# A change to a kernel

A Trainium2 kernel in Tile. Each change is traced through the code before it is run; then its result is given, and at the end why.

## The inputs

From the reference program:

~~~python
D_MODEL = 2048
BATCH = 1
SEQ = 256
DEPTH = 2
HEAD_DIM = 128
ROPE_THETA = 500000.0
ROPE_DIM = HEAD_DIM // 4
N_MEM = 256
X_HEADS = 4
MOBA_HEADS = 8
MOBA_BLOCK = 256
MOBA_TOPK = 3
MOBA_QCHUNK = 32
NSA_HEADS = 8
NSA_GROUPS = 2
NSA_CMP_LEN = 32
NSA_CMP_STRIDE = 16
NSA_SEL_LEN = 64
NSA_TOPK = 16
NSA_WINDOW = 512
NSA_QCHUNK = 64
WIN_QBLOCK = 128
RET_HEADS = 8
RET_DK = 256
RET_DV = 512
RET_CHUNK = 128
RET_THETA = 10000.0
D_FF = 5632
CONV_WIDTH = 3
N_EVEN = (DEPTH + 1) // 2
N_ODD = DEPTH // 2
RMS_EPS = 1e-6
NEG = -1e30
FORCE = 1e9
AB_SIZES = (MOBA_HEADS * HEAD_DIM,) * 3 + (NSA_HEADS * HEAD_DIM,) + (NSA_GROUPS * HEAD_DIM,) * 6 + (NSA_HEADS * 3,)
AB_COLS = sum(AB_SIZES)
C_SIZES = (RET_HEADS * RET_DK,) * 2 + (RET_HEADS * RET_DV,) * 2
C_COLS = sum(C_SIZES)
kernel_name = 'hybrid_moba_nsa_retention_convffn'
~~~

The reference program's inputs, by name, type and shape:

~~~text
x: float32 [1, 256, 2048]
mem: float32 [1, 256, 2048]
positions: int32 [1, 256]
norm_mix: float32 [2, 2048]
norm_cross: float32 [2, 2048]
norm_ffn: float32 [2, 2048]
norm_mem: float32 [2048]
norm_final: float32 [2048]
w_in_ab: float32 [1, 2048, 5656]
cmp_pe_k: float32 [1, 32, 128]
cmp_w1_k: float32 [1, 4096, 128]
cmp_w2_k: float32 [1, 128, 128]
cmp_pe_v: float32 [1, 32, 128]
cmp_w1_v: float32 [1, 4096, 128]
cmp_w2_v: float32 [1, 128, 128]
w_out_ab: float32 [1, 2048, 2048]
w_in_c: float32 [1, 2048, 12288]
ret_gn: float32 [1, 8, 512]
w_out_c: float32 [1, 4096, 2048]
w_q_x: float32 [2, 2048, 512]
w_kv_x: float32 [2, 2048, 1024]
w_o_x: float32 [2, 512, 2048]
w_up: float32 [2, 2048, 11264]
conv_w: float32 [2, 3, 11264]
conv_b: float32 [2, 11264]
w_down: float32 [2, 5632, 2048]
~~~

## The kernel

This version passes the check below.

~~~python
from contextlib import ExitStack
from collections import deque
from itertools import chain
import numpy as np
import concourse.bass as bass
import concourse.tile as tile
from concourse import mybir
from concourse._compat import with_exitstack
from concourse.masks import make_identity
F32 = mybir.dt.float32
F32R = mybir.dt.float32r
BF16 = mybir.dt.bfloat16
I32 = mybir.dt.int32
AF = mybir.ActivationFunctionType
ALU = mybir.AluOpType
AX = mybir.AxisListType
P = 128
S = 256
D = 2048
ND = D // P
EPS = 1e-6
NEG = -1e30
D_FF = 5632
NFF = D_FF // P
RET_HEADS = 8
FFN_CHUNKS = (6, 6, 8, 8, 8, 8)
MAGIC = 12582912.0
PI_IN = 3.1415925
def pieces(value, n, bits, top):
    out, rest, q = [], float(value), float(top)
    for _ in range(n):
        p = np.floor(rest / q) * q
        out.append(float(p))
        rest -= p
        q /= 2.0**bits
    out.append(float(np.float32(rest)))
    return out
@with_exitstack
def hybrid_kernel(ctx: ExitStack, tc: tile.TileContext, a, out):
    nc = tc.nc
    pe, act, dve, pool = nc.tensor, nc.scalar, nc.vector, nc.gpsimd
    sb = ctx.enter_context(tc.tile_pool(name="sb", bufs=1))
    ps = ctx.enter_context(tc.tile_pool(name="ps", bufs=1, space=bass.MemoryType.PSUM))
    count = [0]
    def new(shape, dt=F32, tag=None, bufs=1):
        count[0] += 1
        name = f"t{count[0]}"
        return sb.tile(shape, dt, name=name, tag=tag or name, bufs=bufs)
    def work(shape=(P, S), tag="w", bufs=12):
        return new(list(shape), F32, tag, bufs)
    def long():
        return new([P, 512], F32, "long", 9)
    def small(n):
        return new([P, n], F32, "small", 12)
    def acc_tile():
        count[0] += 1
        return ps.tile([P, 2, 512], F32, name=f"acc{count[0]}", tag="acc", bufs=2)
    def bank():
        count[0] += 1
        return ps.tile([P, 512], F32, name=f"bank{count[0]}", tag="bank", bufs=4)
    def slab_tile():
        return new([P, 2 * S], F32R, "xs", 32)
    ident = new([P, P])
    make_identity(nc, ident)
    ones = new([P, P])
    pool.memset(ones, 1.0)
    eps = new([P, 1])
    pool.memset(eps, EPS)
    ident_bf = new([P, P], BF16)
    def raw_tile():
        return new([P, 1024], F32, "raw", 4)
    class Tokens:
        def __init__(self, name, squares):
            self.src, self.parts, self.sq = a[name][0], {}, None
            if squares:
                self.sq = small(8)
        def load(self, i):
            for t in range(2):
                p = self.parts[t, i] = long()
                nc.sync.dma_start(p, self.src[t * P : (t + 1) * P, i * 512 : (i + 1) * 512])
        def slab(self, s):
            b = bank()
            for t in range(2):
                pe.transpose(b[:, t * P : (t + 1) * P], self.parts[t, s // 4][:, s % 4 * P : (s % 4 + 1) * P], ident)
            return b[:, 0:S]
        def squares(self, i):
            for t in range(2):
                junk = new([P, 512], F32, "p", 7)
                c = 4 * t + i
                act.activation(junk, self.parts[t, i], AF.Square, accum_out=self.sq[:, c : c + 1])
        def rms(self):
            v = small(2)
            dve.tensor_reduce(v, self.sq.rearrange("p (t i) -> p t i", t=2), axis=AX.X, op=ALU.add)
            return rsqrt_of(v, D)
    gains = {}
    def load_gains(key, srcs, eng=pool):
        n = sum(r for _, r in srcs)
        rows = work((P, P))
        r0 = 0
        for ap, r in srcs:
            eng.dma_start(rows[r0 : r0 + r, :], ap)
            r0 += r
        b = bank()
        pe.transpose(b[:, 0:n], rows[0:n, :], ident[0:n, 0:n])
        gains[key] = new([P, n])
        dve.tensor_copy(gains[key], b[:, 0:n])
    def per_slab(ap):
        return ap.rearrange("(s p) -> s p", p=P)
    class Norm:
        def __init__(self):
            self.acc = None
        def add(self, h):
            if self.acc is None:
                self.acc = new([P, S], F32, "nacc", 2)
                act.activation(self.acc, h, AF.Square)
            else:
                sq = work()
                act.activation(sq, h, AF.Square)
                dve.tensor_add(self.acc, self.acc, sq)
        def row(self):
            self.c = rsqrt_col(self.acc, D)
            self.r = new([P, S], F32, "rstd", 2)
            act.activation(self.r, on_rows(self.c), AF.Copy)
            return self.r
    def rsqrt_col(sums, n):
        b = bank()
        for t in range(2):
            pe.matmul(b[:, t : t + 1], sums[:, t * P : (t + 1) * P], ones[:, 0:1], start=True, stop=True)
        return rsqrt_of(b[:, 0:2], n)
    def rsqrt_of(sums, n):
        v = small(2)
        dve.tensor_scalar(v, sums, 1.0 / n, EPS, op0=ALU.mult, op1=ALU.add)
        i = new([P, 2], I32, "smalli", 4)
        dve.tensor_scalar(i, v.bitcast(I32), 1, None, op0=ALU.logical_shift_right)
        r = new([P, 2], I32, "rcol", 4)
        dve.tensor_scalar(r, i, -1.0, 1597463007.0, op0=ALU.mult, op1=ALU.add)
        r = r.bitcast(F32)
        dve.tensor_scalar_mul(v, v, -0.5)
        for _ in range(3):
            q = small(2)
            dve.tensor_mul(q, r, r)
            dve.tensor_mul(q, q, v)
            dve.scalar_tensor_tensor(r, q, 1.5, r, op0=ALU.add, op1=ALU.mult)
        return r
    def on_rows(col):
        b = bank()
        for t in range(2):
            pe.matmul(b[:, t * P : (t + 1) * P], col[:, t : t + 1].to_broadcast([P, P]), ident, start=True, stop=True)
        return b[:, 0:S]
    def xhat_hi(x, h, gcol):
        act.activation(x[:, 0:S], h, AF.Copy, scale=gcol)
    def xhat_lo(x, h, gcol):
        dve.scalar_tensor_tensor(x[:, S:], h, gcol, x[:, 0:S].bitcast(F32), op0=ALU.mult, op1=ALU.subtract)
    def xhat(h, gcol):
        x = slab_tile()
        xhat_hi(x, h, gcol)
        xhat_lo(x, h, gcol)
        return x
    def split(src):
        x = slab_tile()
        act.activation(x[:, 0:S], src, AF.Copy)
        dve.tensor_sub(x[:, S:], src, x[:, 0:S].bitcast(F32))
        return x
    def weights(w, s0, ns, c0, ncol):
        per = 1024 // ncol
        for r0 in range(0, ns, per):
            m = min(per, ns - r0)
            raw, hi, lo = raw_tile(), new([P, 1024], F32R, "whi", 4), new([P, 1024], F32R, "wlo", 4)
            row = (s0 + r0) * P
            nc.sync.dma_start(raw[:, 0 : m * ncol].rearrange("p (s c) -> p s c", c=ncol),
                              w[row : row + m * P, c0 : c0 + ncol].rearrange("(s p) c -> p s c", p=P))
            act.activation(hi[:, 0 : m * ncol], raw[:, 0 : m * ncol], AF.Copy)
            dve.tensor_sub(lo[:, 0 : m * ncol], raw[:, 0 : m * ncol], hi[:, 0 : m * ncol].bitcast(F32))
            for i in range(m):
                yield hi[:, i * ncol : (i + 1) * ncol], lo[:, i * ncol : (i + 1) * ncol]
    def product_b(w, xs, c0, evac, s0=0, n=2):
        run(product_b_steps(weights(w, s0, len(xs), c0, 2 * P), xs, evac), n=n)
    side = deque()
    def pump(n=2):
        for g in [side[i] for i in range(min(n, len(side)))]:
            if next(g, run) is run:
                side.remove(g)
    def run(*gens, n=2):
        gens = list(gens)
        while gens:
            for g in list(gens):
                if next(g, run) is run:
                    gens.remove(g)
                pump(n)
    def product_b_steps(ws, xs, evac, step=4, n=None):
        acc = acc_tile()
        n = n or len(xs)
        for k in range(n):
            hi, lo = next(ws)
            x = xs[k]
            for j in range(2):
                def hh(stop):
                    pe.matmul(acc[:, j, :], hi[:, j * P : (j + 1) * P], x, start=(k == 0), stop=stop)
                def lh():
                    pe.matmul(acc[:, j, 0:S], lo[:, j * P : (j + 1) * P], x[:, 0:S], start=False, stop=False)
                if k == n - 1:
                    lh()
                    hh(True)
                else:
                    hh(False)
                    lh()
            if k % step == step - 1 and k < n - 1:
                yield
        for j in range(2):
            evac(j, acc[:, j, :])
    def product_n(w, xs, c0, evac):
        b = bank()
        n = len(xs)
        ws = list(weights(w, 0, n, c0, 2 * P))
        for j in range(2):
            o, c = b[:, j * S : (j + 1) * S], slice(j * P, (j + 1) * P)
            for k, (hi, lo) in enumerate(ws):
                xh, xl = xs[k][:, 0:S], xs[k][:, S:]
                pe.matmul(o, hi[:, c], xh, start=(k == 0), stop=False)
                pe.matmul(o, hi[:, c], xl, start=False, stop=False)
                pe.matmul(o, lo[:, c], xh, start=False, stop=(k == n - 1))
        for j in range(2):
            evac(j, b[:, j * S : (j + 1) * S])
    def product_a(w, xs, c0, ncol, evac, n=2):
        run(product_a_steps(w, xs, c0, ncol, evac), n=n)
    def product_a_steps(w, xs, c0, ncol, evac):
        ws = weights(w, 0, len(xs), c0, ncol)
        acc = acc_tile()
        n = len(xs)
        for k in range(n):
            hi, lo = next(ws)
            for t in range(2):
                o = acc[:, t, 0:ncol]
                xh = xs[k][:, t * P : (t + 1) * P]
                xl = xs[k][:, S + t * P : S + (t + 1) * P]
                pe.matmul(o, xh, hi, start=(k == 0), stop=False)
                pe.matmul(o, xh, lo, start=False, stop=False)
                pe.matmul(o, xl, hi, start=False, stop=(k == n - 1))
            if (k + 1) % max(1, 1024 // ncol) == 0 and k < n - 1:
                yield
        for t in range(2):
            evac(t, acc[:, t, 0:ncol])
    def halves(acc):
        t = work()
        act.activation(t, acc[:, S:], AF.Copy)
        u = work()
        dve.tensor_add(u, acc[:, 0:S], t)
        return u
    def into(dst, acc, row):
        dve.tensor_mul(dst, halves(acc), row)
    hT = [new([P, S]) for _ in range(ND)]
    def feed(norm, xs, g):
        def f(s):
            xs.append(xhat(hT[s], g[:, s : s + 1]))
            norm.add(hT[s])
        return f
    x_in = Tokens("x", True)
    xs_mix = []
    held = [[], []]
    parts = [weights(a["w_in_ab"][0], 0, ND, 4096 + 256 * i, 256) for i in range(2)]
    ready = [deque(), deque()]
    first = [product_b_steps(iter(ready[i].popleft, None), xs_mix, lambda j, acc, i=i: held[i].append(halves(acc)), n=ND)
             for i in range(2)]
    engines = {mybir.EngineType.Activation, mybir.EngineType.DVE, mybir.EngineType.PE}
    with tc.manual_schedule(engines=engines):
        load_gains("mix", [(a["norm_mix"].rearrange("l (s p) -> (l s) p", p=P), 32)], nc.sync)
        for i in range(5):
            if i < 4:
                x_in.load(i)
                quad = range(4 * i, 4 * i + 4)
                for s in quad:
                    dve.tensor_copy(hT[s], x_in.slab(s))
                for s in quad:
                    xs_mix.append(slab_tile())
                    xhat_hi(xs_mix[s], hT[s], gains["mix"][:, s : s + 1])
                for s in quad:
                    xhat_lo(xs_mix[s], hT[s], gains["mix"][:, s : s + 1])
            if i > 0:
                for g in first:
                    next(g, None)
            if i < 4:
                for w, r in zip(parts, ready):
                    r.extend(next(w) for _ in range(4))
                x_in.squares(i)
        col = x_in.rms()
        row = new([P, S], F32, "rstd", 2)
        act.activation(row, on_rows(col), AF.Copy)
        kcv = [long().rearrange("p (g n) -> p g n", g=2) for _ in range(2)]
        for i in range(2):
            for j in range(2):
                dve.tensor_mul(kcv[i][:, j, :], held[i][j], row)
        load_gains("cross", [(a["norm_cross"].rearrange("l (s p) -> (l s) p", p=P), 32), (per_slab(a["norm_mem"]), 16)])
        load_gains("ffn", [(a["norm_ffn"].rearrange("l (s p) -> (l s) p", p=P), 32), (per_slab(a["norm_final"]), 16)])
        load_gains("misc", [(a["ret_gn"][0].rearrange("h (s p) -> (h s) p", p=P), 32), (a["cmp_pe_k"][0], 32),
                            (a["cmp_pe_v"][0], 32)])
        misc = gains["misc"]
        tri_f = work((P, P))
        pool.dma_start(tri_f, a["c_tri"])
        tri = new([P, P], BF16)
        dve.tensor_copy(tri, tri_f)
        dve.tensor_copy(ident_bf, ident)
        cmask = new([P, 2, 16])
        pool.dma_start(cmask, a["c_cmask"])
        conv = []
        for l in range(2):
            cp = new([P, 4, 88])
            for i in range(4):
                r = work((P, P))
                src = a["conv_w"][l, i] if i < 3 else a["conv_b"][l]
                pool.dma_start(r[0:88, :], src.rearrange("(j p) -> j p", p=P))
                b = bank()
                pe.transpose(b[:, 0:88], r[0:88, :], ident[0:88, 0:88])
                dve.tensor_copy(cp[:, i, :], b[:, 0:88])
            conv.append(cp)
    posi = new([P, S], I32, "w", 12)
    pool.dma_start(posi, a["positions"][0].partition_broadcast(P))
    posf = work()
    dve.tensor_copy(posf, posi)
    cst = new([P, 4])
    pool.dma_start(cst, a["c_cols"])
    ang = new([P, 512], F32, "p", 7)
    dve.tensor_scalar_mul(ang[:, 0:S], posf, cst[:, 0:1])
    dve.tensor_scalar_mul(ang[:, S:], posf, cst[:, 1:2])
    def reduce(x, period, parts):
        k = new([P, 512], F32, "p", 7)
        dve.tensor_scalar(k, x, 1.0 / period, MAGIC, op0=ALU.mult, op1=ALU.add)
        dve.tensor_scalar(k, k, MAGIC, None, op0=ALU.subtract)
        for c in parts:
            dve.scalar_tensor_tensor(x, k, -c, x, op0=ALU.mult, op1=ALU.add)
    two_pi = 2.0 * np.pi
    reduce(ang, two_pi * 4096, pieces(two_pi * 4096, 6, 7, 256.0))
    reduce(ang, two_pi, pieces(two_pi, 4, 7, 2.0**-4))
    ang_c = new([P, 512], F32, "p", 7)
    dve.tensor_scalar(ang_c, ang, np.pi / 2, -two_pi, op0=ALU.is_gt, op1=ALU.mult)
    dve.scalar_tensor_tensor(ang_c, ang, np.pi / 2, ang_c, op0=ALU.add, op1=ALU.add)
    sin_l, cos_l = [], []
    for src, dst in ((ang, sin_l), (ang_c, cos_l)):
        dve.tensor_scalar(src, src, PI_IN, -PI_IN, op0=ALU.min, op1=ALU.max)
        for half in (1, 0):
            t = new([P, S]) if half == 0 else new([P, S], F32, "k", 12)
            act.activation(t, src[:, half * S : half * S + S], AF.Sin)
            dst.append(t)
    def softmax(s, spans, scale=1.0, gate=None):
        p = new([P, 512], F32, "p", 7)
        nm, sm, r = small(2), small(2), small(2)
        for t, (c0, c1) in enumerate(spans):
            dve.tensor_reduce(nm[:, t : t + 1], s[:, c0:c1], axis=AX.X, op=ALU.max, negate=True)
        if scale != 1.0:
            dve.tensor_scalar_mul(nm, nm, scale)
        for t, (c0, c1) in enumerate(spans):
            act.activation(p[:, c0:c1], s[:, c0:c1], AF.Exp, bias=nm[:, t : t + 1], scale=scale,
                           accum_out=sm[:, t : t + 1])
        dve.reciprocal(r, sm)
        if gate is not None:
            dve.tensor_mul(r, r, gate)
        for t, (c0, c1) in enumerate(spans):
            dve.tensor_scalar_mul(p[:, c0:c1], p[:, c0:c1], r[:, t : t + 1])
        return p
    def transposed(p, blocks, width):
        b = bank()
        for i, (t, kb) in enumerate(blocks):
            c = t * width + kb * P
            pe.transpose(b[:, i * P : (i + 1) * P], p[:, c : c + P], ident)
        n = len(blocks) * P
        pt = new([P, 512], F32, "p", 7)
        act.activation(pt[:, 0:n], b[:, 0:n], AF.Copy)
        return pt
    CAUSAL = ((0, P), (P, 3 * P))
    def causal(q, k, gate=None):
        s = bank()
        pe.matmul(s[:, 0:P], q[:, 0:P], k[:, 0:P], start=True, stop=False)
        pe.matmul(s[:, 0:P], ident_bf, tri, start=False, stop=True)
        pe.matmul(s[:, P : 3 * P], q[:, P:], k, start=True, stop=False)
        pe.matmul(s[:, 2 * P : 3 * P], ident_bf, tri, start=False, stop=True)
        return softmax(s, CAUSAL, 1.0, gate)
    def causal_t(p):
        return transposed(p, [(0, 0), (0, 1), (0, 2)], 0)
    def pv(o, v, pt, c0, first=True, last=True):
        pe.matmul(o[:, 0:S], v[0][:, c0 : c0 + P], pt[:, 0:S], start=first, stop=False)
        pe.matmul(o[:, P:S], v[1][:, c0 : c0 + P], pt[:, S : 3 * P], start=False, stop=last)
    mem_rms = []
    def cross(l, xs, norm, head_done):
        row = norm.row()
        region = ExitStack()
        region.enter_context(tc.manual_schedule(engines={mybir.EngineType.PE}))
        scale = P**-0.5
        qt, kt = [], []
        def ev_q(j, acc):
            q = new([P, S], F32, "k", 12)
            into(q, acc, row)
            qt.append(q)
        mem = Tokens("mem", not mem_rms)
        xm = []
        def mem_steps():
            for i in range(4):
                mem.load(i)
            for i in range(4):
                for s in range(4 * i, 4 * i + 4):
                    xm.append(xhat(mem.slab(s), gains["cross"][:, 32 + s : 33 + s]))
                if not mem_rms:
                    mem.squares(i)
                yield
        side.append(mem_steps())
        product_b(a["w_q_x"][l], xs, 0, ev_q)
        product_b(a["w_q_x"][l], xs, 2 * P, ev_q)
        if not mem_rms:
            c, r = new([P, 2]), new([P, S])
            dve.tensor_copy(c, mem.rms())
            act.activation(r, on_rows(c), AF.Copy)
            mem_rms.extend((r, c))
        r_mem, c_mem = mem_rms
        def ev_k(j, acc):
            k = new([P, S], F32, "k", 12)
            into(k, acc, r_mem)
            kt.append(k)
        os, vs = [None] * 4, {}
        def head(h):
            yield
            s = bank()
            for t in range(2):
                pe.matmul(s[:, t * S : (t + 1) * S], qt[h][:, t * P : (t + 1) * P], kt[h], start=True, stop=True)
            p = softmax(s, ((0, S), (S, 2 * S)), scale)
            yield
            pt = transposed(p, [(t, kb) for kb in range(2) for t in range(2)], S)
            while h // 2 not in vs:
                yield
            v, c = vs[h // 2], h % 2 * P
            o = bank()
            for kb in range(2):
                pe.matmul(o[:, 0:S], v[:, kb, c : c + P], pt[:, kb * S : (kb + 1) * S], start=(kb == 0), stop=(kb == 1))
            os[h] = split(o[:, 0:S])
        for blk in range(2):
            product_b(a["w_kv_x"][l], xm, blk * 2 * P, ev_k, n=4)
            side.extend(head(2 * blk + i) for i in range(2))
        for blk in range(2):
            v = long().rearrange("p (t c) -> p t c", t=2)
            product_a(a["w_kv_x"][l], xm, 512 + blk * 2 * P, 2 * P,
                      lambda t, acc: act.activation(v[:, t, :], acc, AF.Copy, scale=c_mem[:, t : t + 1]), n=4)
            vs[blk] = v
        while side:
            pump(4)
        region.close()
        for blk in range(ND // 2):
            product_n(a["w_o_x"][l], os, blk * 2 * P, residual(2 * blk, head_done))
    def residual(s0, done=None):
        def ev(j, acc):
            h = hT[s0 + j]
            dve.tensor_add(h, h, acc[:, 0:S])
            if acc.shape[-1] > S:
                dve.tensor_add(h, h, acc[:, S:])
            if done is not None:
                done(s0 + j)
        return ev
    def out_product(w, xs, s0, done=None):
        for blk in range(ND // 2):
            product_b(w, xs, blk * 2 * P, residual(2 * blk, done), s0=s0)
    def mixer_ab(xs, row, col, kcv):
        w = a["w_in_ab"][0]
        scale = P**-0.5
        cos_k, cos_q, row_q = new([P, S], F32, "tabs", 3), new([P, S], F32, "tabs", 3), new([P, S], F32, "tabs", 3)
        sin_k = new([32, S])
        dve.tensor_copy(cos_k, row)
        dve.tensor_mul(cos_k[0:32, :], row[0:32, :], cos_l[0][0:32, :])
        dve.tensor_scalar_mul(cos_q, cos_k, scale)
        dve.tensor_scalar_mul(row_q, row, scale)
        dve.scalar_tensor_tensor(sin_k, sin_l[0][0:32, :], cst[0:32, 2:3], row[0:32, :], op0=ALU.mult, op1=ALU.mult)
        swap = [(i + 16) % 32 for i in range(32)]
        def rotated(dst, u, isq):
            m = work()
            dve.stream_shuffle(m[0:32, :], u[0:32, :], swap)
            dve.tensor_mul(dst, u, cos_q if isq else cos_k)
            dve.scalar_tensor_tensor(m[0:32, :], m[0:32, :], scale if isq else 1.0, sin_k, op0=ALU.mult, op1=ALU.mult)
            dve.tensor_add(dst[0:32, :], dst[0:32, :], m[0:32, :])
        def block(c0, ev):
            product_b(w, xs, c0, ev)
        def compress(i, kind, t, done):
            es = []
            v = t.rearrange("p g (n l) -> p l g n", l=16)
            for f in range(2):
                pe_t = misc[:, 32 + 32 * i + 16 * f : 48 + 32 * i + 16 * f]
                e = long()[:, 0:480].rearrange("p (l g n) -> p l g n", l=16, g=2)
                for g in range(2):
                    dve.tensor_add(e[:, :, g, :], v[:, :, g, f : f + 15], pe_t.unsqueeze(2).to_broadcast([P, 16, 15]))
                es.append(e)
            hp = bank()
            w1 = a["cmp_w1_" + kind][0].rearrange("(l d) j -> d l j", d=P)
            w2 = new([P, P], F32, "cmp_w2", 1)
            nc.sync.dma_start(w2, a["cmp_w2_" + kind][0])
            for f in range(4):
                r = raw_tile().rearrange("p (l j) -> p l j", j=P)
                nc.sync.dma_start(r, w1[:, 8 * f : 8 * f + 8, :])
                yield
                for li in range(8):
                    ll = 8 * f + li
                    pe.matmul(hp[:, 0:30], r[:, li, :], es[f // 2][:, ll % 16].rearrange("p g n -> p (g n)"),
                              start=(ll == 0), stop=(ll == 31))
            ex = small(32)
            act.activation(ex[:, 0:30], hp[:, 0:30], AF.Exp, scale=-1.0)
            dve.tensor_scalar_add(ex[:, 0:30], ex[:, 0:30], 1.0)
            dve.reciprocal(ex[:, 0:30], ex[:, 0:30])
            yield
            if kind == "k":
                hs = small(32)
                dve.tensor_mul(hs[:, 0:30], hp[:, 0:30], ex[:, 0:30])
                b = bank()
                pe.matmul(b[:, 0:30], w2, hs[:, 0:30], start=True, stop=True)
                kc = new([P, 2, 15])
                dve.tensor_copy(kc.rearrange("p g n -> p (g n)"), b[:, 0:30])
                done.append(kc)
            else:
                vcs = []
                for g in range(2):
                    hs = new([P, 4, 32], F32, "cmp_hs", 1)
                    pool.memset(hs, 0.0)
                    for r in range(4):
                        dve.tensor_mul(hs[:, r, 0:15], hp[:, 15 * g : 15 * g + 15], ex[:, 15 * g : 15 * g + 15])
                    b = bank()
                    pe.matmul(b[:, 0:P], hs.rearrange("p r n -> p (r n)"), w2, start=True, stop=True)
                    vc = new([P, P])
                    dve.tensor_copy(vc, b[:, 0:P])
                    vcs.append(vc)
                done.append(vcs)
        vs = long().rearrange("p (t c) -> p t c", t=2)
        vw = long().rearrange("p (t c) -> p t c", t=2)
        ks = [long().rearrange("p (g n) -> p g n", g=2) for _ in range(2)]
        gate = new([P, 2, 24])
        def ev_w(t, acc):
            act.activation(vw[:, t, :], acc[:, 0:256], AF.Copy, scale=col[:, t : t + 1])
            dve.tensor_scalar(gate[:, t, :], acc[:, 256:280], col[:, t : t + 1], -1.0, op0=ALU.mult, op1=ALU.mult)
        comp = []
        side.append(compress(0, "k", kcv[0], comp))
        product_a(w, xs, 4864, 256, lambda t, acc: act.activation(vs[:, t, :], acc, AF.Copy, scale=col[:, t : t + 1]))
        product_a(w, xs, 5376, 280, ev_w)
        act.activation(gate, gate, AF.Exp)
        dve.tensor_scalar_add(gate, gate, 1.0)
        dve.reciprocal(gate, gate)
        side.append(compress(1, "v", kcv[1], comp))
        block(4608, lambda j, acc: rotated(ks[0][:, j, :], halves(acc), False))
        block(5120, lambda j, acc: rotated(ks[1][:, j, :], halves(acc), False))
        while side:
            pump()
        kc, vc = comp
        gate_v = gate.rearrange("p t (h c) -> p t h c", c=3)
        def nsa_queries(g, blk, qr, qu):
            def ev(j, acc):
                u = halves(acc)
                q0 = new([P, S], F32, "k", 12)
                dve.tensor_mul(q0, u, row_q)
                q1 = new([P, S], F32, "k", 12)
                rotated(q1, u, True)
                qu.append(q0)
                qr.append(q1)
            block(3072 + (2 * g + blk) * 2 * P, ev)
        def nsa_group(g, qr, qu):
            yield
            sc = bank()
            scv = sc[:, 0:128].rearrange("p (t r n) -> p t r n", t=2, r=4)
            for t in range(2):
                for r in range(4):
                    pe.matmul(scv[:, t, r, 0:15], qu[r][:, t * P : (t + 1) * P], kc[:, g, :], start=True, stop=True)
            e = work((P, 2, 4, 16))
            pcp = work((P, 2, 4, 32))
            pool.memset(pcp, 0.0)
            for t in range(2):
                dve.tensor_add(e[:, t, :, 0:15], scv[:, t, :, 0:15],
                               cmask[:, t, 0:15].unsqueeze(1).to_broadcast([P, 4, 15]))
            mx = small(8)
            mxv = mx.rearrange("p (t r) -> p t r", t=2)
            dve.tensor_reduce(mxv, e[:, :, :, 0:15], axis=AX.X, op=ALU.max)
            dve.tensor_scalar_max(mx, mx, -1e29)
            for t in range(2):
                dve.tensor_sub(e[:, t, :, 0:15], e[:, t, :, 0:15],
                               mxv[:, t, :].unsqueeze(2).to_broadcast([P, 4, 15]))
            act.activation(e[:, :, :, 0:15], e[:, :, :, 0:15], AF.Exp)
            sm = small(8)
            smv = sm.rearrange("p (t r) -> p t r", t=2)
            dve.tensor_reduce(smv, e[:, :, :, 0:15], axis=AX.X, op=ALU.add)
            dve.tensor_scalar_max(sm, sm, 1e-30)
            dve.reciprocal(sm, sm)
            dve.tensor_mul(smv, smv, gate_v[:, :, 4 * g : 4 * g + 4, 0])
            for t in range(2):
                dve.tensor_mul(pcp[:, t, :, 0:15], e[:, t, :, 0:15],
                               smv[:, t, :].unsqueeze(2).to_broadcast([P, 4, 15]))
            side.extend(nsa_head(g, r, qr[r]) for r in range(4))
            yield
            b = bank()
            for t in range(2):
                pe.transpose(b[:, t * P : (t + 1) * P], pcp[:, t].rearrange("p r n -> p (r n)"), ident)
            pct = work()
            dve.tensor_copy(pct, b[:, 0:S])
            pcts[g] = pct
        def nsa_head(g, r, q):
            h = 4 * g + r
            p_s = causal(q, ks[0][:, g, :], gate_v[:, :, h, 1])
            p_w = causal(q, ks[1][:, g, :], gate_v[:, :, h, 2])
            yield
            t_s, t_w = causal_t(p_s), causal_t(p_w)
            yield
            o = bank()
            pe.matmul(o[:, 0:S], vc[g][32 * r : 32 * r + 32, :], pcts[g][32 * r : 32 * r + 32, :], start=True, stop=False)
            pv(o, (vs[:, 0], vs[:, 1]), t_s, g * P, first=False, last=False)
            pv(o, (vw[:, 0], vw[:, 1]), t_w, g * P, first=False)
            os[8 + h] = split(o[:, 0:S])
        def moba_head(i, q, k, v):
            yield
            p = causal(q, k)
            yield
            t = causal_t(p)
            yield
            o = bank()
            pv(o, v, t, (i % 4) * P)
            os[i] = split(o[:, 0:S])
        os, pcts = [None] * 16, {}
        for g in range(2):
            qr, qu = [], []
            for blk in range(2):
                nsa_queries(g, blk, qr, qu)
            side.append(nsa_group(g, qr, qu))
        for quad in range(2):
            v = [long(), long()]
            product_a(w, xs, 2048 + quad * 512, 512,
                      lambda t, acc: act.activation(v[t], acc, AF.Copy, scale=col[:, t : t + 1]))
            for pair in range(2):
                i0 = 4 * quad + 2 * pair
                qs, kk = [], []
                def evq(j, acc):
                    q = new([P, S], F32, "k", 12)
                    rotated(q, halves(acc), True)
                    qs.append(q)
                def evk(j, acc):
                    k = new([P, S], F32, "k", 12)
                    rotated(k, halves(acc), False)
                    kk.append(k)
                block(i0 * P, evq)
                block(1024 + i0 * P, evk)
                side.extend(moba_head(i0 + j, qs[j], kk[j], v) for j in range(2))
        order = list(range(8, 16)) + list(range(0, 8))
        return order, os
    def ffn(l, xs, norm, done):
        row = norm.row()
        cp = conv[l]
        w_up, w_down = a["w_up"][l], a["w_down"][l]
        def convolved(acc, j):
            t = work()
            act.activation(t, acc[:, S:], AF.Copy)
            u = long()[:, 0 : S + 2]
            pool.memset(u[:, 0:2], 0.0)
            dve.tensor_add(t, acc[:, 0:S], t)
            dve.tensor_mul(u[:, 2:], t, row)
            c = work()
            act.activation(c, u[:, 2:], AF.Identity, bias=cp[:, 3, j : j + 1], scale=cp[:, 2, j : j + 1])
            dve.scalar_tensor_tensor(c, u[:, 1 : S + 1], cp[:, 1, j : j + 1], c, op0=ALU.mult, op1=ALU.add)
            dve.scalar_tensor_tensor(c, u[:, 0:S], cp[:, 0, j : j + 1], c, op0=ALU.mult, op1=ALU.add)
            return c
        def up(s0, n):
            os = []
            for pair in range(n // 2):
                j0 = s0 + 2 * pair
                gs = []
                def ev_gate(j, acc):
                    c = convolved(acc, j0 + j)
                    sg = new([P, S], F32, "k", 12)
                    act.activation(sg, c, AF.Silu)
                    gs.append(sg)
                def ev_val(j, acc):
                    c = convolved(acc, NFF + j0 + j)
                    dve.tensor_mul(c, c, gs[j])
                    os.append(split(c))
                product_b(w_up, xs, j0 * P, ev_gate)
                product_b(w_up, xs, (NFF + j0) * P, ev_val)
            return os
        s0, prev = 0, None
        for n in FFN_CHUNKS:
            os = up(s0, n)
            if prev is not None:
                out_product(w_down, prev[1], prev[0])
            prev = (s0, os)
            s0 += n
        out_product(w_down, prev[1], prev[0], done)
    def mixer_c(xs, norm, done):
        row, col = norm.row(), norm.c
        w = a["w_in_c"][0]
        cos_r, sin_r = new([P, S], F32, "tabs", 3), new([P, S], F32, "tabs", 3)
        dve.tensor_mul(cos_r, cos_l[1], row)
        dve.tensor_mul(sin_r, sin_l[1], row)
        def rot_block(c0):
            us = []
            product_b(w, xs, c0, lambda j, acc: us.append(halves(acc)))
            r = long().rearrange("p (d n) -> p d n", d=2)
            m = work()
            dve.tensor_mul(r[:, 0, :], us[0], cos_r)
            dve.tensor_mul(m, us[1], sin_r)
            dve.tensor_sub(r[:, 0, :], r[:, 0, :], m)
            m = work()
            dve.tensor_mul(r[:, 1, :], us[0], sin_r)
            dve.tensor_mul(m, us[1], cos_r)
            dve.tensor_add(r[:, 1, :], r[:, 1, :], m)
            return r
        def head(h):
            dec = new([P, S], F32, "k", 12)
            pool.dma_start(dec, a["c_decay"][h])
            q = rot_block(h * 2 * P)
            k = rot_block(D + h * 2 * P)
            v = [long(), long()]
            def ev_v(t, acc):
                sm = small(1)
                act.activation(v[t], acc, AF.Identity, scale=col[:, t : t + 1], accum_out=sm)
                dve.tensor_scalar_mul(sm, sm, -1.0 / 512)
                dve.tensor_scalar_add(v[t], v[t], sm)
            product_a(w, xs, 2 * D + h * 512, 512, ev_v)
            sgs = []
            y = [long(), long()]
            def ev_g(j, acc):
                u = work()
                into(u, acc, row)
                g = new([P, S], F32, "k", 12)
                act.activation(g, u, AF.Silu)
                sgs.append(g)
            def attend():
                sp = bank()
                for d in range(2):
                    pe.matmul(sp[:, 0:S], k[:, d, 0:P], q[:, d, :], start=(d == 0), stop=(d == 1))
                for d in range(2):
                    pe.matmul(sp[:, S : S + P], k[:, d, P:], q[:, d, P:], start=(d == 0), stop=(d == 1))
                pr = new([P, 512], F32, "p", 7)
                dve.tensor_mul(pr[:, 0:S], sp[:, 0:S], dec)
                dve.tensor_mul(pr[:, S : S + P], sp[:, S : S + P], dec[:, 0:P])
                yield
                ssq = None
                for half in range(2):
                    b = bank()
                    for i in range(2):
                        c0 = (2 * half + i) * P
                        o = b[:, i * S : (i + 1) * S]
                        pe.matmul(o, v[0][:, c0 : c0 + P], pr[:, 0:S], start=True, stop=False)
                        pe.matmul(o[:, P:], v[1][:, c0 : c0 + P], pr[:, S : S + P], start=False, stop=True)
                    act.activation(y[half], b, AF.Copy)
                    sq = new([P, 512], F32, "p", 7)
                    act.activation(sq, b, AF.Square)
                    part = work()
                    dve.tensor_add(part, sq[:, 0:S], sq[:, S:])
                    if half:
                        dve.tensor_add(ssq, ssq, part)
                    else:
                        ssq = part
                yield
                yield
                c = rsqrt_col(ssq, 512)
                yield
                yield
                rs = work()
                act.activation(rs, on_rows(c), AF.Copy)
                for s in range(4):
                    ys = y[s // 2][:, s % 2 * S : (s % 2 + 1) * S]
                    dve.scalar_tensor_tensor(ys, ys, misc[:, 4 * h + s : 4 * h + s + 1], rs, op0=ALU.mult, op1=ALU.mult)
            side.append(attend())
            for blk in range(2):
                product_b(w, xs, 2 * D + 4096 + h * 512 + blk * 2 * P, ev_g)
            assert not side
            os = []
            for s in range(4):
                z = work()
                dve.tensor_mul(z, y[s // 2][:, s % 2 * S : (s % 2 + 1) * S], sgs[s])
                os.append(split(z))
            return os
        prev = None
        for hp in range(RET_HEADS // 2):
            with tc.manual_schedule(engines={mybir.EngineType.PE}):
                os = head(2 * hp) + head(2 * hp + 1)
            if prev is not None:
                out_product(a["w_out_c"][0], prev[1], prev[0])
            prev = (8 * hp, os)
        out_product(a["w_out_c"][0], prev[1], prev[0], done)
    n_cross = Norm()
    xs_c = []
    fc = feed(n_cross, xs_c, gains["cross"])
    class Ordered:
        def __init__(self, order, os):
            self.order, self.os = order, os
        def __getitem__(self, k):
            return self.os[self.order[k]]
    def mix_out(blk, os):
        w = a["w_out_ab"][0]
        ws = chain(weights(w, 8, 8, blk * 2 * P, 2 * P), weights(w, 0, 8, blk * 2 * P, 2 * P))
        return product_b_steps(ws, os, residual(2 * blk, fc), n=ND)
    with tc.manual_schedule(engines={mybir.EngineType.PE}):
        os = Ordered(*mixer_ab(xs_mix, row, col, kcv))
        print("side", len(side)); run(mix_out(0, os), mix_out(1, os))
    assert not side
    for blk in range(2, ND // 2):
        run(mix_out(blk, os))
    n_ffn = Norm()
    xs_f = []
    cross(0, xs_c, n_cross, feed(n_ffn, xs_f, gains["ffn"]))
    n_mix = Norm()
    xs_m = []
    ffn(0, xs_f, n_ffn, feed(n_mix, xs_m, gains["mix"][:, ND:]))
    n_cross = Norm()
    xs_c = []
    mixer_c(xs_m, n_mix, feed(n_cross, xs_c, gains["cross"][:, ND : 2 * ND]))
    n_ffn = Norm()
    xs_f = []
    cross(1, xs_c, n_cross, feed(n_ffn, xs_f, gains["ffn"][:, ND : 2 * ND]))
    n_fin = Norm()
    fin = {}
    def final(s):
        n_fin.add(hT[s])
        y = work()
        act.activation(y, hT[s], AF.Copy, scale=gains["ffn"][:, 32 + s : 33 + s])
        b = bank()
        for t in range(2):
            if s % 4 == 0:
                fin[t, s // 4] = new([P, 512], F32, "xs", 32)
            pe.transpose(b[:, t * P : (t + 1) * P], y[:, t * P : (t + 1) * P], ident)
            act.activation(fin[t, s // 4][:, s % 4 * P : (s % 4 + 1) * P], b[:, t * P : (t + 1) * P], AF.Copy)
    ffn(1, xs_f, n_ffn, final)
    c_fin = rsqrt_col(n_fin.acc, D)
    for q in range(4):
        for t in range(2):
            o = fin[t, q]
            if t == 0:
                dve.tensor_scalar_mul(o, o, c_fin[:, t : t + 1])
            else:
                act.activation(o, o, AF.Copy, scale=c_fin[:, t : t + 1])
            (nc.sync if t == 0 else act).dma_start(out[0, t * P : (t + 1) * P, q * 512 : (q + 1) * 512], o)
def constants():
    q, k = np.arange(P)[:, None], np.arange(P)[None, :]
    tri = np.where(k <= q, 0.0, NEG).astype(np.float32)
    tok = np.arange(2)[None, :, None] * P + np.arange(P)[:, None, None]
    cmask = np.where(np.arange(16)[None, None, :] * 16 + 31 <= tok, 0.0, NEG).astype(np.float32)
    def inv(theta, half):
        e = -np.arange(half, dtype=np.float32) / np.float32(half)
        return np.power(np.float64(np.float32(theta)), e.astype(np.float64)).astype(np.float32)
    cols = np.zeros((P, 4), np.float32)
    cols[:, 0] = inv(10000.0, 128)
    cols[:, 1] = inv(500000.0, 16)[np.arange(P) % 16]
    cols[:, 2] = np.where(np.arange(P) % 32 < 16, -1.0, 1.0)
    g = 1.0 - 2.0 ** (-5.0 - np.arange(RET_HEADS))
    n, m = np.arange(2 * P)[None, None, :], np.arange(P)[None, :, None]
    decay = np.where(n >= m, g[:, None, None] ** np.maximum(n - m, 0), 0.0) / 16.0
    return {"c_tri": tri, "c_cmask": cmask, "c_cols": cols, "c_decay": decay.astype(np.float32)}
_INS = ['x', 'mem', 'positions', 'norm_mix', 'norm_cross', 'norm_ffn', 'norm_mem', 'norm_final', 'w_in_ab',
        'cmp_pe_k', 'cmp_w1_k', 'cmp_w2_k', 'cmp_pe_v', 'cmp_w1_v', 'cmp_w2_v', 'w_out_ab', 'w_in_c', 'ret_gn',
        'w_out_c', 'w_q_x', 'w_kv_x', 'w_o_x', 'w_up', 'conv_w', 'conv_b', 'w_down']
def kernel(**inputs):
    import concourse.bacc as _bacc
    from concourse.bass_utils import run_bass_kernel_spmd as _run
    nc = _bacc.Bacc("TRN2", target_bir_lowering=False, num_devices=1)
    arrays, args = {}, {}
    data = {n: np.ascontiguousarray(inputs[n]) for n in _INS}
    data.update(constants())
    for name, v in data.items():
        arrays[f"in_{name}_dram"] = v
        args[name] = nc.dram_tensor(f"in_{name}_dram", v.shape, mybir.dt.from_np(v.dtype), kind="ExternalInput").ap()
    out = nc.dram_tensor("out_0_dram", (1, S, D), F32, kind="ExternalOutput").ap()
    with tile.TileContext(nc) as tc:
        hybrid_kernel(tc, args, out)
    r = _run(nc, [arrays], core_ids=[0])
    return r.results[0]["out_0_dram"]
~~~

## The check

Each version is built for the chip and then run in the instruction-level simulator with its race detector on. The run must end, and the outputs must be finite and agree with the reference within bounds. A version can fail by a data race, a semaphore race, a deadlock, NaN or inf, wrong values, a read of memory that it has not written, or a refusal by the build. The simulator fills memory that was never written with NaN and refuses most reads of bytes that still belong to an earlier tile. Tile gives a tile its slot at its first write; tiles of one tag take their slots in the order in which the code first writes them, while other ready work may be reordered; a deadlock over slots is found when the kernel is built.

## Change 1, to the kernel above

~~~diff
--- before.py
+++ after.py
@@ -117,10 +117,17 @@
                 sq = work()
                 act.activation(sq, h, AF.Square)
                 dve.tensor_add(self.acc, self.acc, sq)
+        def row_steps(self):
+            self.r = new([P, S], F32, "rstd", 2)
+            yield
+            yield
+            self.c = rsqrt_col(self.acc, D)
+            yield
+            yield
+            act.activation(self.r, on_rows(self.c), AF.Copy)
         def row(self):
-            self.c = rsqrt_col(self.acc, D)
-            self.r = new([P, S], F32, "rstd", 2)
-            act.activation(self.r, on_rows(self.c), AF.Copy)
+            for _ in self.row_steps():
+                pass
             return self.r
     def rsqrt_col(sums, n):
         b = bank()
@@ -283,35 +290,32 @@
                     r.extend(next(w) for _ in range(4))
                 x_in.squares(i)
         col = x_in.rms()
-        row = new([P, S], F32, "rstd", 2)
-        act.activation(row, on_rows(col), AF.Copy)
-        kcv = [long().rearrange("p (g n) -> p g n", g=2) for _ in range(2)]
-        for i in range(2):
-            for j in range(2):
-                dve.tensor_mul(kcv[i][:, j, :], held[i][j], row)
-        load_gains("cross", [(a["norm_cross"].rearrange("l (s p) -> (l s) p", p=P), 32), (per_slab(a["norm_mem"]), 16)])
-        load_gains("ffn", [(a["norm_ffn"].rearrange("l (s p) -> (l s) p", p=P), 32), (per_slab(a["norm_final"]), 16)])
+    row = new([P, S], F32, "rstd", 2)
+    kcv = [long().rearrange("p (g n) -> p g n", g=2) for _ in range(2)]
+    conv = [new([P, 4, 88]) for _ in range(2)]
+    tri = new([P, P], BF16)
+    cmask = new([P, 2, 16])
+    def setup_steps():
         load_gains("misc", [(a["ret_gn"][0].rearrange("h (s p) -> (h s) p", p=P), 32), (a["cmp_pe_k"][0], 32),
                             (a["cmp_pe_v"][0], 32)])
-        misc = gains["misc"]
+        yield
         tri_f = work((P, P))
         pool.dma_start(tri_f, a["c_tri"])
-        tri = new([P, P], BF16)
         dve.tensor_copy(tri, tri_f)
         dve.tensor_copy(ident_bf, ident)
-        cmask = new([P, 2, 16])
         pool.dma_start(cmask, a["c_cmask"])
-        conv = []
+        load_gains("cross", [(a["norm_cross"].rearrange("l (s p) -> (l s) p", p=P), 32), (per_slab(a["norm_mem"]), 16)])
+        yield
+        load_gains("ffn", [(a["norm_ffn"].rearrange("l (s p) -> (l s) p", p=P), 32), (per_slab(a["norm_final"]), 16)])
         for l in range(2):
-            cp = new([P, 4, 88])
             for i in range(4):
+                yield
                 r = work((P, P))
                 src = a["conv_w"][l, i] if i < 3 else a["conv_b"][l]
                 pool.dma_start(r[0:88, :], src.rearrange("(j p) -> j p", p=P))
                 b = bank()
                 pe.transpose(b[:, 0:88], r[0:88, :], ident[0:88, 0:88])
-                dve.tensor_copy(cp[:, i, :], b[:, 0:88])
-            conv.append(cp)
+                dve.tensor_copy(conv[l][:, i, :], b[:, 0:88])
     posi = new([P, S], I32, "w", 12)
     pool.dma_start(posi, a["positions"][0].partition_broadcast(P))
     posf = work()
@@ -380,14 +384,13 @@
         pe.matmul(o[:, P:S], v[1][:, c0 : c0 + P], pt[:, S : 3 * P], start=False, stop=last)
     mem_rms = []
     def cross(l, xs, norm, head_done):
-        row = norm.row()
         region = ExitStack()
         region.enter_context(tc.manual_schedule(engines={mybir.EngineType.PE}))
         scale = P**-0.5
         qt, kt = [], []
         def ev_q(j, acc):
             q = new([P, S], F32, "k", 12)
-            into(q, acc, row)
+            into(q, acc, norm.r)
             qt.append(q)
         mem = Tokens("mem", not mem_rms)
         xm = []
@@ -400,9 +403,8 @@
                 if not mem_rms:
                     mem.squares(i)
                 yield
-        side.append(mem_steps())
-        product_b(a["w_q_x"][l], xs, 0, ev_q)
-        product_b(a["w_q_x"][l], xs, 2 * P, ev_q)
+        side.extend((norm.row_steps(), mem_steps()))
+        run(*[product_b_steps(weights(a["w_q_x"][l], 0, ND, 2 * P * blk, 2 * P), xs, ev_q) for blk in range(2)])
         if not mem_rms:
             c, r = new([P, 2]), new([P, S])
             dve.tensor_copy(c, mem.rms())
@@ -420,6 +422,7 @@
             for t in range(2):
                 pe.matmul(s[:, t * S : (t + 1) * S], qt[h][:, t * P : (t + 1) * P], kt[h], start=True, stop=True)
             p = softmax(s, ((0, S), (S, 2 * S)), scale)
+            yield
             yield
             pt = transposed(p, [(t, kb) for kb in range(2) for t in range(2)], S)
             while h // 2 not in vs:
@@ -459,11 +462,17 @@
         scale = P**-0.5
         cos_k, cos_q, row_q = new([P, S], F32, "tabs", 3), new([P, S], F32, "tabs", 3), new([P, S], F32, "tabs", 3)
         sin_k = new([32, S])
-        dve.tensor_copy(cos_k, row)
-        dve.tensor_mul(cos_k[0:32, :], row[0:32, :], cos_l[0][0:32, :])
-        dve.tensor_scalar_mul(cos_q, cos_k, scale)
-        dve.tensor_scalar_mul(row_q, row, scale)
-        dve.scalar_tensor_tensor(sin_k, sin_l[0][0:32, :], cst[0:32, 2:3], row[0:32, :], op0=ALU.mult, op1=ALU.mult)
+        def start_steps():
+            act.activation(row, on_rows(col), AF.Copy)
+            for i in range(2):
+                for j in range(2):
+                    dve.tensor_mul(kcv[i][:, j, :], held[i][j], row)
+            yield
+            dve.tensor_copy(cos_k, row)
+            dve.tensor_mul(cos_k[0:32, :], row[0:32, :], cos_l[0][0:32, :])
+            dve.tensor_scalar_mul(cos_q, cos_k, scale)
+            dve.tensor_scalar_mul(row_q, row, scale)
+            dve.scalar_tensor_tensor(sin_k, sin_l[0][0:32, :], cst[0:32, 2:3], row[0:32, :], op0=ALU.mult, op1=ALU.mult)
         swap = [(i + 16) % 32 for i in range(32)]
         def rotated(dst, u, isq):
             m = work()
@@ -474,6 +483,9 @@
         def block(c0, ev):
             product_b(w, xs, c0, ev)
         def compress(i, kind, t, done):
+            while "misc" not in gains:
+                yield
+            misc = gains["misc"]
             es = []
             v = t.rearrange("p g (n l) -> p l g n", l=16)
             for f in range(2):
@@ -498,6 +510,7 @@
             act.activation(ex[:, 0:30], hp[:, 0:30], AF.Exp, scale=-1.0)
             dve.tensor_scalar_add(ex[:, 0:30], ex[:, 0:30], 1.0)
             dve.reciprocal(ex[:, 0:30], ex[:, 0:30])
+            yield
             yield
             if kind == "k":
                 hs = small(32)
@@ -528,6 +541,7 @@
             act.activation(vw[:, t, :], acc[:, 0:256], AF.Copy, scale=col[:, t : t + 1])
             dve.tensor_scalar(gate[:, t, :], acc[:, 256:280], col[:, t : t + 1], -1.0, op0=ALU.mult, op1=ALU.mult)
         comp = []
+        side.extend((start_steps(), setup_steps()))
         side.append(compress(0, "k", kcv[0], comp))
         product_a(w, xs, 4864, 256, lambda t, acc: act.activation(vs[:, t, :], acc, AF.Copy, scale=col[:, t : t + 1]))
         product_a(w, xs, 5376, 280, ev_w)
@@ -583,6 +597,8 @@
                                smv[:, t, :].unsqueeze(2).to_broadcast([P, 4, 15]))
             side.extend(nsa_head(g, r, qr[r]) for r in range(4))
             yield
+            yield
+            yield
             b = bank()
             for t in range(2):
                 pe.transpose(b[:, t * P : (t + 1) * P], pcp[:, t].rearrange("p r n -> p (r n)"), ident)
@@ -593,6 +609,7 @@
             h = 4 * g + r
             p_s = causal(q, ks[0][:, g, :], gate_v[:, :, h, 1])
             p_w = causal(q, ks[1][:, g, :], gate_v[:, :, h, 2])
+            yield
             yield
             t_s, t_w = causal_t(p_s), causal_t(p_w)
             yield
@@ -752,7 +769,7 @@
                 act.activation(rs, on_rows(c), AF.Copy)
                 for s in range(4):
                     ys = y[s // 2][:, s % 2 * S : (s % 2 + 1) * S]
-                    dve.scalar_tensor_tensor(ys, ys, misc[:, 4 * h + s : 4 * h + s + 1], rs, op0=ALU.mult, op1=ALU.mult)
+                    dve.scalar_tensor_tensor(ys, ys, gains["misc"][:, 4 * h + s : 4 * h + s + 1], rs, op0=ALU.mult, op1=ALU.mult)
             side.append(attend())
             for blk in range(2):
                 product_b(w, xs, 2 * D + 4096 + h * 512 + blk * 2 * P, ev_g)
@@ -773,7 +790,6 @@
         out_product(a["w_out_c"][0], prev[1], prev[0], done)
     n_cross = Norm()
     xs_c = []
-    fc = feed(n_cross, xs_c, gains["cross"])
     class Ordered:
         def __init__(self, order, os):
             self.order, self.os = order, os
@@ -785,7 +801,8 @@
         return product_b_steps(ws, os, residual(2 * blk, fc), n=ND)
     with tc.manual_schedule(engines={mybir.EngineType.PE}):
         os = Ordered(*mixer_ab(xs_mix, row, col, kcv))
-        print("side", len(side)); run(mix_out(0, os), mix_out(1, os))
+        fc = feed(n_cross, xs_c, gains["cross"])
+        run(mix_out(0, os), mix_out(1, os))
     assert not side
     for blk in range(2, ND // 2):
         run(mix_out(blk, os))
~~~

### Trace

1. Hunks in order.
- `Norm.row_steps` is `row` cut by four yields; `row` drains it. Tags rstd, rcol, small, smalli, bank.
- The first manual region ends after `col = x_in.rms()`. `row`, `kcv`, `conv`, `tri`, `cmask` are declared outside it; the loads move into `setup_steps`.
- `cross`: the row generator joins `side`, `ev_q` reads `norm.r`, and both query products run together (acc tag, 2 slots). `head` gains a yield.
- `mixer_ab`: `start_steps` writes `row`, `kcv` and the rotary tables. `compress` polls `gains` and gains a yield (`cmp_w2`, 1 slot).
- `nsa_group` gains two yields, `nsa_head` one.
- `mixer_c` reads `gains["misc"]`; `fc` is built after `mixer_ab`.

2. Is `norm.r` written before `ev_q` reads it? `run` calls `next`, then `pump(2)`. `product_b_steps` with 16 slabs yields at k=3, 7, 11 and evacuates on its fourth `next`. Two generators give the order g0 p1 g1 p2 g0 p3 g1 p4 g0 p5 g1 p6 g0. `row_steps` sits in the first two entries of `side`: p1 creates r, p2 is idle, p3 runs `rsqrt_col`, p4 is idle, p5 runs the `act.activation(self.r, ...)`. g0 evacuates after p6. The write comes first by one pump, and Tile then orders the read behind it. `qt` is filled 0,1 by g0 and 2,3 by g1, as the heads index it.

3. Is `xm` complete before the kv product? `mem_steps` builds four slabs per `next`, so all 16 exist after p4, and the last `mem.squares(3)` too. `mem.rms()` follows `run`. The xs tag holds 16 of `xs_c` and 16 of `xm`, 32 of 32. Eight `long` tiles for mem fit 9. Both acc slots are taken, and nothing in `side` takes a third. Each product's weight group of four slabs dies at its yield, so whi and wlo stay within 4.

4. Can `start_steps` be late? Its first pump comes after the first `next` of `product_a(w, xs, 4864, ...)`, whose evacuation reads only `col`. p1 writes `row` from `on_rows(col)` and all four halves of `kcv`; p2 writes `cos_k`, `cos_q`, `row_q`, `sin_k`. The first `rotated` is in block 4608, after p10. The waiting `held` tiles keep four of the 12 w slots, and posi and posf need two more. `sin_l[0]` and `cos_l[0]` hold two k slots, released at p2.

5. Does `compress` find its inputs? Through p1 and p2 the first two entries are start and setup. p1 runs `load_gains("misc", ...)`. `compress(0)` first advances at p3, with "misc" present and `kcv[0]` written at p1.

6. `cmp_w2` has one slot, so may `compress(1)` start before `compress(0)` ends? That would make a write wait for a release lying later in the PE's manual order. `compress(0)` needs seven calls: four to the yields in the f loop, one to the exp yield, one for the new yield, one to finish. These are p3 to p9. The 256-column product has 3 yields, so four pumps. The 280-column one has 1024//280 = 3 and yields at k=2, 5, 8, 11, 14, so six pumps. `compress(1)` is appended after p10. It first runs at p11, one pump clear.

7. `setup_steps` has 2+8 yields and ends on its eleventh call, p11. `tri`, `ident_bf` and `cmask` are written on its second. `while side: pump()` drains everything before `kc, vc = comp`, so `gains["cross"]`, `gains["ffn"]`, `conv` and both `comp` entries exist, k first. `fc` is built after that. No remaining line uses the removed outer `misc`.

8. `long` slots in mixer_ab: kcv 2, es 2, vs and vw 2 make 6. `compress(1)` adds 2, when `kcv[0]` and the first es are already dead, and ks adds 2. At most 7 are live, within 9. Banks: each `compress` holds one `hp`, never both, and setup or start adds one transient; 4 suffice.

9. Does a head read `pcts[g]` before it is set? The group appends its heads on call 2 and sets `pcts[g]` on call 5. A head reads it on call 4. In the tightest case group and head advance together: calls (3,1), (4,2), (5,3); then the head's call 4. Since the group precedes its heads in `side`, a head cannot gain on this. `KeyError` is excluded.

10. k slots with longer heads. Number pumps from the append of group 0, whose queries hold 8. Pump 2 frees `qu`; pump 3 frees one `qr`. Group 1's first block evacuates after pump 3: 3+4 = 7. Heads 1 and 2 run `causal` at pumps 6 and 7. The second block evacuates after pump 7: 1+4+4 = 9 of 12. The 512-column product gives pumps 9 to 16; h3 ends at 13, g1 finishes at 15. h4 ends at 17, h5 at 19, h6 at 21, h7 at 23. Moba pair 0,1 is appended after 24, and its four calls fit the next block.

11. p slots: two nsa heads hold two tiles each and a transpose adds one, 5 of 7. In `cross`, four heads hold one p or pt each, plus one, again 5. The group's `pcp` held longer adds one to w, together with two `pct` and three evacuation tiles: well under 12.

12. Does `mix_out` meet a `None`? Only moba heads 6 and 7 remain in `side`; they finish at the fourth pump of the joint run. The first two calls of each product read `os[8..15]`, all set. k=8 to 15 start after the fourth pump. So `Ordered` returns tiles, and `assert not side` holds.

13. Operands and accumulation. The moved instructions keep engines and memories: GpSimd issues DMAs and SBUF memsets only, and transposes go to their own banks. The Trainium skill (PSUM) says a `first_mm` clears bits over its bank and quadrants. `row_steps` and setup use fresh `bank()` tiles, and the two query products have separate acc tiles, each half one bank, so interleaving clears no open group. `hp` likewise keeps its bank across yields. In `mixer_c`, `norm.row()` is evaluated before `norm.c`, which is then set.

14. Weighing. Every deferred write precedes its first read in traced order, and every tag stays within its slots. The riskiest new accesses are the single `cmp_w2` slot, closed by `product_a(w, xs, 5376, 280, ev_w)` supplying six pumps, and `into(q, acc, norm.r)`, closed by the fifth pump before g0's fourth call. The forecast is a pass, with residual doubt over scheduler behaviour around the tighter interleaving.

Verdict before the run: it passes the check (chance of passing: 86 in 100).

### Result

The version passed the check.

## Why change 1 passed

A near version read memory that it had not written, or went out of bounds:

~~~text
RuntimeError: Attempt to read data for sbuf tensor t114_456 (id: 100) accessed memory that's uninitialized
~~~

From that version to this one:

~~~diff
--- before.py
+++ after.py
@@ -297,9 +297,4 @@
     cmask = new([P, 2, 16])
     def setup_steps():
-        act.activation(row, on_rows(col), AF.Copy)
-        for i in range(2):
-            for j in range(2):
-                dve.tensor_mul(kcv[i][:, j, :], held[i][j], row)
-        yield
         load_gains("misc", [(a["ret_gn"][0].rearrange("h (s p) -> (h s) p", p=P), 32), (a["cmp_pe_k"][0], 32),
                             (a["cmp_pe_v"][0], 32)])
@@ -468,9 +463,15 @@
         cos_k, cos_q, row_q = new([P, S], F32, "tabs", 3), new([P, S], F32, "tabs", 3), new([P, S], F32, "tabs", 3)
         sin_k = new([32, S])
-        dve.tensor_copy(cos_k, row)
-        dve.tensor_mul(cos_k[0:32, :], row[0:32, :], cos_l[0][0:32, :])
-        dve.tensor_scalar_mul(cos_q, cos_k, scale)
-        dve.tensor_scalar_mul(row_q, row, scale)
-        dve.scalar_tensor_tensor(sin_k, sin_l[0][0:32, :], cst[0:32, 2:3], row[0:32, :], op0=ALU.mult, op1=ALU.mult)
+        def start_steps():
+            act.activation(row, on_rows(col), AF.Copy)
+            for i in range(2):
+                for j in range(2):
+                    dve.tensor_mul(kcv[i][:, j, :], held[i][j], row)
+            yield
+            dve.tensor_copy(cos_k, row)
+            dve.tensor_mul(cos_k[0:32, :], row[0:32, :], cos_l[0][0:32, :])
+            dve.tensor_scalar_mul(cos_q, cos_k, scale)
+            dve.tensor_scalar_mul(row_q, row, scale)
+            dve.scalar_tensor_tensor(sin_k, sin_l[0][0:32, :], cst[0:32, 2:3], row[0:32, :], op0=ALU.mult, op1=ALU.mult)
         swap = [(i + 16) % 32 for i in range(32)]
         def rotated(dst, u, isq):
@@ -541,5 +542,5 @@
             dve.tensor_scalar(gate[:, t, :], acc[:, 256:280], col[:, t : t + 1], -1.0, op0=ALU.mult, op1=ALU.mult)
         comp = []
-        side.append(setup_steps())
+        side.extend((start_steps(), setup_steps()))
         side.append(compress(0, "k", kcv[0], comp))
         product_a(w, xs, 4864, 256, lambda t, acc: act.activation(vs[:, t, :], acc, AF.Copy, scale=col[:, t : t + 1]))
~~~

The easiest place to break is the start of `mixer_ab`. `row` is now only declared at top level, and its single write, `act.activation(row, on_rows(col), AF.Copy)`, sits in a generator that does nothing until a pump reaches it. The passing version puts the readers in the same generator: `dve.tensor_copy(cos_k, row)` and the other table lines follow the write by one `yield` in `start_steps`. It is first in `side.extend((start_steps(), setup_steps()))`, so pump 1 writes `row` and `kcv`, pump 2 writes the tables, and the first `rotated` comes after pump 10.

The near version kept that write in `setup_steps` but left `dve.tensor_copy(cos_k, row)` eager in the body of `mixer_ab`, ahead of `side.append(setup_steps())`. The read was therefore issued before any pump could issue the write. The message, a read of an SBUF tensor that is "uninitialized", fits this. The number in `t114_456` is the one that `count` gave the tile: counting the calls of `new`, `acc_tile` and `bank` from `ident` through `col = x_in.rms()` gives 113, so the next tile, `row`, is `t114`. The deciding rule comes from the code and the message: a generator body takes effect only when advanced, Tile orders conflicting accesses as issued, and the simulator refuses most reads of never-written bytes. Before the change, `row` was written eagerly right after `col = x_in.rms()`. A chip run was not run.

The trace in hindsight. The forecast was right. Step 4 decided it: it places the write of `row` and `kcv` at pump 1, the tables at pump 2 and the first `rotated` after pump 10. Recounted, 4 and 6 pumps make 10; `compress(0)` spans pumps 3 to 9 and `compress(1)` starts at 11; `setup_steps` ends on call 11; the group sets `pcts[g]` on call 5. The result settles, for this build and the simulator, the doubt left about scheduler behaviour. No step rested on left-out lines, though step 14 ranked `cmp_w2` and `norm.r` above the `row` write that the near version broke.

To carry over. When an eager write is moved into a generator that a side queue advances later, list every reader of that tile and check that each is issued after the pump that runs the write, including plain statements standing before the generator is queued.
